# A change to a kernel

A Trainium2 kernel in raw Bass. Each change is traced through the code before it is run; then its result is given, and at the end why.

## The inputs

From the reference program:

~~~python
D_MODEL = 1024
BATCH = 1
SEQ = 512
DEPTH = 2
DEC_BATCH = 8
DEC_SEQ = 16
PAST_LEN = 128
CHUNK = 64
Q_BLOCK = 128
N_EVEN = (DEPTH + 1) // 2
N_ODD = DEPTH // 2
D_FF = ((8 * D_MODEL // 3 + 127) // 128) * 128
EPS = 1e-6
NEG_INF = -1e30
LRU_W = D_MODEL // 2
LRU_BLOCKS = 8
LRU_BLOCK = LRU_W // LRU_BLOCKS
LRU_C = 8.0
CONV_W = 4
FOX_HEADS = 8
FOX_DH = (D_MODEL // 2) // FOX_HEADS
FOX_W = FOX_HEADS * FOX_DH
EVEN_MIX_W = LRU_W + FOX_W
EVEN_PROJ = 2 * LRU_W + 3 * FOX_W + FOX_HEADS
DIFF_HEADS = 8
DIFF_DH = D_MODEL // (2 * DIFF_HEADS)
DIFF_W = DIFF_HEADS * 2 * DIFF_DH
ROT_DIM = DIFF_DH // 4
ROPE_THETA = 500000.0
kernel_name = 'streaming_hybrid_rglru_fox_diffattn_step'
_drawn_inputs = setup_inputs
def setup_inputs(seed: int = 0) -> dict:
    key = jax.random.key(seed)
    ks = jax.random.split(key, 24)
    nrm = jax.random.normal
    f32 = jnp.float32
    u = jax.random.uniform(ks[18], (N_EVEN, LRU_W), f32, 0.9, 0.999)
    s = u ** (1.0 / LRU_C)
    return {
        'x_prompt': nrm(ks[0], (BATCH, SEQ, D_MODEL), f32),
        'x_sample': nrm(ks[1], (DEC_BATCH, DEC_SEQ, D_MODEL), f32),
        'cache_fox_k': nrm(ks[2], (N_EVEN, DEC_BATCH, PAST_LEN, FOX_HEADS, FOX_DH), f32),
        'cache_fox_v': nrm(ks[3], (N_EVEN, DEC_BATCH, PAST_LEN, FOX_HEADS, FOX_DH), f32),
        'cache_fox_logf': jax.nn.log_sigmoid(2.0 + 0.5 * nrm(ks[4], (N_EVEN, DEC_BATCH, PAST_LEN, FOX_HEADS), f32)),
        'state_lru_h': 0.5 * nrm(ks[5], (N_EVEN, DEC_BATCH, LRU_W), f32),
        'state_lru_conv': nrm(ks[6], (N_EVEN, DEC_BATCH, CONV_W - 1, LRU_W), f32),
        'cache_diff_k': nrm(ks[7], (N_ODD, DEC_BATCH, PAST_LEN, DIFF_HEADS, 2 * DIFF_DH), f32),
        'cache_diff_v': nrm(ks[8], (N_ODD, DEC_BATCH, PAST_LEN, DIFF_HEADS, 2 * DIFF_DH), f32),
        'norm_g': 1.0 + 0.05 * nrm(ks[9], (DEPTH, 6, D_MODEL), f32),
        'w_ffn_in': nrm(ks[10], (DEPTH, 2, D_MODEL, 2 * D_FF), f32) * D_MODEL ** -0.5,
        'w_ffn_out': nrm(ks[11], (DEPTH, 2, D_FF, D_MODEL), f32) * D_FF ** -0.5,
        'w_in_even': nrm(ks[12], (N_EVEN, D_MODEL, EVEN_PROJ), f32) * D_MODEL ** -0.5,
        'b_fox_f': 2.0 + 0.5 * nrm(ks[13], (N_EVEN, FOX_HEADS), f32),
        'lru_conv_w': nrm(ks[14], (N_EVEN, CONV_W, LRU_W), f32) * CONV_W ** -0.5,
        'lru_conv_b': 0.01 * nrm(ks[15], (N_EVEN, LRU_W), f32),
        'lru_w_gates': nrm(ks[16], (N_EVEN, LRU_BLOCKS, LRU_BLOCK, 2 * LRU_BLOCK), f32) * LRU_BLOCK ** -0.5,
        'lru_b_gates': 0.01 * nrm(ks[17], (N_EVEN, LRU_BLOCKS, 2 * LRU_BLOCK), f32),
        'lru_lambda': jnp.log(s) - jnp.log1p(-s),
        'w_out_even': nrm(ks[19], (N_EVEN, EVEN_MIX_W, D_MODEL), f32) * EVEN_MIX_W ** -0.5,
        'w_in_odd': nrm(ks[20], (N_ODD, D_MODEL, 3 * DIFF_W), f32) * D_MODEL ** -0.5,
        'diff_lambda': 0.1 * nrm(ks[21], (N_ODD, 4, DIFF_DH), f32),
        'diff_subln_g': 1.0 + 0.05 * nrm(ks[22], (N_ODD, 2 * DIFF_DH), f32),
        'w_out_odd': nrm(ks[23], (N_ODD, DIFF_W, D_MODEL), f32) * DIFF_W ** -0.5,
    }
def setup_inputs(seed=0):
    import zlib
    import numpy as np
    out = dict(_drawn_inputs(seed))
    spreads = {}
    factors = {'lru_b_gates': 8.0}
    for name, (base, spread) in spreads.items():
        noise = np.random.default_rng([zlib.crc32(name.encode()), seed]).standard_normal(out[name].shape)
        drawn = base * np.exp(spread * noise) if base else spread * noise
        out[name] = jnp.asarray(drawn.astype(out[name].dtype))
    for name, factor in factors.items():
        out[name] = (out[name] * factor).astype(out[name].dtype)
    return out
~~~

## The kernel

This version passes the check below. Parts that the changes do not touch are left out, as marked.

~~~python
from contextlib import ExitStack
import concourse.bass as bass
from concourse import mybir
F32 = mybir.dt.float32
F32R = mybir.dt.float32r
ACT = mybir.ActivationFunctionType
ALU = mybir.AluOpType
AX = mybir.AxisListType
P = 128
EPS = 1e-6
D = 1024
KD = D // P
SEQ = 512
NS, TS = 8, 16
PAST = 128
TOK = SEQ + NS * TS
NT = TOK // P
NP = SEQ // P
FF = 2816
KF = FF // P
HALVES = [(0, 384), (384, 256)]
TILES = [(0, 1, 2), (3, 4)]
LW = 512
CL = LW // P
NH = 8
# ... lines 26 to 29 left out
UW = UP + NS * US
CHUNK = 64
NEG = -1e30
LAM_INIT = 0.8 - 0.6 * 2.718281828459045 ** -0.3
BW = 512
SLOT = D + HALVES[0][1]
C_ID, C_UT, C_ONE, C_SL, C_NT, C_NC, C_UB = (i * P for i in (0, 1, 2, 4, 5, 6, 7))
# ... lines 37 to 39 left out
C_ALL = C_NS + TS
# ... lines 41 to 56 left out
RAW = {}
# ... lines 58 to 100 left out
def build_trunk(nc, a, o):
    ctx = ExitStack()
    with ctx:
# ... lines 104 to 108 left out
        def sem(name):
            return ctx.enter_context(nc.semaphore(name))
        BLOCK = HK * HT * 4
# ... lines 112 to 115 left out
        tok = at_byte("tok", 0, [P, NT, D], back=4 * BLOCK)
# ... lines 117 to 124 left out
        arena = at_byte("arena", 12 * NT * D, [P, 3 * NT * D])
        w_apart = at_byte("w_apart", 0, [P, 4 * D], F32R, back=4 * (3 * NT * D - APART_AT))
        scratch = at_byte("scratch", 4 * D, [P, D])
        con = at_byte("con", 4 * C_ALL, [P, C_ALL])
# ... lines 129 to 131 left out
        ps = ctx.enter_context(nc.psum_tensor("ps", [P, 8, 512], F32))
        psf = ps[:, :, :].rearrange("p b n -> p (b n)")
        def view(t, at, *dims):
            n = 1
            for d in dims:
                n *= d
            flat = t[:, at:at + n]
            if len(dims) == 1:
                return flat
            names = "abcd"[:len(dims)]
            return flat.rearrange("p (%s) -> p %s" % (" ".join(names), " ".join(names)),
                                  **{k: d for k, d in zip(names[1:], dims[1:])})
# ... lines 144 to 169 left out
        lgf = view(small, 48, NT, NH)
# ... lines 171 to 176 left out
        cq = view(small, 480, NP, NH)
        h0a = small[:, 320:328]
        s_ss, s_rs = view(small, 144, 3, NH), view(small, 168, 3, NH)
        ratio = small[:, 192:196]
        ident = con[:, C_ID:C_ID + P]
        ones = con[:, C_ONE:C_ONE + P]
# ... lines 183 to 206 left out
        vs, ss_, gs = sem("vector_step"), sem("scalar_step"), sem("pool_step")
# ... lines 208 to 212 left out
        logf_done = sem("logf_done")
        par_ps, par_done = sem("par_ps"), sem("par_done")
        wg_in = sem("wg_in")
# ... lines 216 to 222 stand in the diff
        gz_done, gs_done, ya_done, ya_hi = sem("gz_done"), sem("gs_done"), sem("ya_done"), sem("ya_hi")
        hl_ready, hl_ps, hl_copied = sem("hl_ready"), sem("hl_ps"), sem("hl_copied")
        lru_end = sem("lru_end")
# ... lines 226 to 231 left out
        kt_mm, kt_done = sem("kt_mm"), sem("kt_done")
        qb_done, ssc_mm, smax_done, sp_done = sem("qb_done"), sem("ssc_mm"), sem("smax_done"), sem("sp_done")
        sa_done, sat_mm, sat_done = sem("sa_done"), sem("sat_mm"), sem("sat_done")
        so_mm, so_done, sot_mm, sot_done = sem("so_mm"), sem("so_done"), sem("sot_mm"), sem("sot_done")
        pn_mm, pn_done, sn_mm, sn_done = sem("pn_mm"), sem("pn_done"), sem("sn_mm"), sem("sn_done")
        lam_exp, lam_sum = sem("lam_exp"), sem("lam_sum")
        nc_mm, nc_done = sem("nc_mm"), sem("nc_done")
        qk_mm, s_read, s_ready, p_done, c_done = sem("qk_mm"), sem("s_read"), sem("s_ready"), sem("p_done"), sem("c_done")
        pt_mm, pt_done, pv_mm, o_done = sem("pt_mm"), sem("pt_done"), sem("pv_mm"), sem("o_done")
        sq_done, srs_done = sem("sq_done"), sem("srs_done")
        block = ctx.enter_context(nc.Block())
        u_pad = view(arena, 0, CL, UW)
        gate = view(arena, CL * UW, CL, TOK)
        at = CL * UW + CL * TOK
        vE = view(arena, at, NT, LW)
        qTE = view(arena, at + NT * LW, CL, TOK)
# ... lines 248 to 254 stand in the diff
        nlb = view(arena, at + 192, P)
        lfp_b = view(arena, at + 320, P)
        lgn = view(arena, at + 448, NT, NH)
        hl_rows = view(arena, at + 488, LW)
        prow = view(arena, 16 * TOK, LW)
        wf_raw = view(arena, 16 * TOK + LW, KD, NH)
        lam_in = view(arena, 16 * TOK + 576, 4, DH)
        lam_pr = view(arena, 16 * TOK + 832, 2, DH)
# ... lines 263 to 265 left out
        hl = view(scratch, LW, CL, P)
        vO = view(arena, 0, NT, D)
        qTO = view(arena, NT * D, KD, TOK)
        kTO = view(arena, 2 * NT * D, KD, TOK)
        rot = [view(att, 640 * i, NT, 2 * NH, 8) for i in range(4)]
        sub_g = small[:, 124:125]
        negc = view(scratch, 0, 2, 512)
# ... lines 273 to 282 left out
        ones3 = con[:, C_ONE:C_ONE + 2 * P]
        cosb = view(con, C_COS, NT, 8)
        sinb = view(con, C_SIN, NT, 8)
        def bank(b, n=512, at=0):
            return ps[:, b, at:at + n]
        def pair_bank(c, which, half, w):
            return bank(4 * (c % 2) + 2 * half + which, w)
        M_BANK = [2, 0, 4, 6, 2]
# ... lines 291 to 294 left out
        def sp_unit(sp, u, it, src):
            b, _, prev = RAW[u]
# ... lines 297 to 376 left out
        def _(sp):
# ... lines 378 to 396 left out
        def raw_wait(eng, u, it):
            b, count, _ = RAW[u]
# ... lines 399 to 418 left out
        def act_hi_b(act, u, it, k, g, free=True):
            act_hi(act, u, it, D, free)
            hi, _ = w_slot(u, it, D + HALVES[g][1])
# ... lines 422 to 429 left out
        def late_slot(u0, k, n=None):
# ... lines 431 to 437 left out
            cols = slice(at0, at0 + D) if n is None else slice(at0 + n * BW, at0 + (n + 1) * BW)
# ... lines 439 to 443 left out
        def act_hi_late(act, u0, k):
# ... lines 445 to 448 left out
            wh, _, hh, _ = late_slot(u0, k)
# ... lines 450 to 501 left out
        def dve_first_sums(dve, f, j):
# ... lines 503 to 508 left out
            nc.vector.tensor_tensor(a21, a21, a22, ALU.add).then_inc(s1_done, 1)
# ... lines 510 to 559 left out
        def dve_after(dve, f, i):
# ... lines 561 to 563 left out
            if name == "P2":
                dve.wait_ge(p1_done, g + 1)
                dve.wait_ge(prod_mm, done_of(f, "P2", j))
                nc.vector.tensor_tensor(p1, p1, bank(b2, HT), ALU.add).then_inc(c11_done, 1)
            elif name == "P7":
                dve.wait_ge(u3_done, g + 1)
                nc.vector.tensor_tensor(u3, u3, bank(b5, HT), ALU.add).then_inc(c22_done, 1)
# ... lines 571 to 574 left out
            elif name == "P3":
                dve.wait_ge(u2_done, g + 1)
                dve.wait_ge(prod_mm, done_of(f, "P3", j))
                nc.vector.tensor_tensor(u2, u2, bank(b5, HT), ALU.add).then_inc(c12_done, 1)
# ... lines 579 to 821 left out
        def pe_row_unit(pe, u, it, k, lhs, tiles, start, stop, before=None, done=None):
            pe.wait_ge(lo_done, reg(slot_no(u) + 1, it, 2))
            wh, wl = w_slot(u, it, D)
            for t in tiles:
# ... lines 826 to 828 left out
                for n in range(2):
                    dst, cols = bank(M_BANK[t] + n), slice(n * BW, (n + 1) * BW)
# ... lines 831 to 862 left out
        def mix_operands(u0):
            def operands(k, t, n):
                hi, lo = w_slot(u0 + k, None, D)
                cols = slice(n * BW, (n + 1) * BW)
# ... lines 867 to 918 left out
        def sq_m(act, p, t):
            m_ready(act, p, t)
            square_after(act, ss_m_done, 5 * p + t + 1)
            nc.scalar.activation(scratch[:, :], m_tile(t), ACT.Square, accum_out=ss_m[:, t:t + 1]).then_inc(ss_m_done, 1)
        def sq_x(act, p, t):
# ... lines 924 to 928 left out
            nc.scalar.activation(scratch[:, :], x[:, t, :], ACT.Square, accum_out=ss_x[:, t:t + 1]).then_inc(ss_x_done, 1)
# ... lines 930 to 977 left out
        def pool_norm(pool, p):
            def inv(t, src, dst, ready, count, done, step):
                pool.wait_ge(ready, count)
                nc.gpsimd.tensor_scalar(vtmp[:, t:t + 1], src[:, t:t + 1], 1.0 / (D * step * step), EPS / (step * step),
                                        ALU.mult, ALU.add).then_inc(gs, 1)
                pool_count[0] += 1
                pool.wait_ge(gs, pool_count[0])
# ... lines 985 to 992 left out
        def post_gain(dve, p, t):
# ... lines 994 to 996 left out
            nc.vector.tensor_tensor(tok[:, t, :], m_tile(t), gain[:, 0, :], ALU.mult).then_inc(m_out, 1)
        def post_add(dve, p, t):
            dve.wait_ge(rs_m_done, 5 * p + t + 1)
            dve.wait_ge(m_out, 5 * p + t + 1)
            nc.vector.scalar_tensor_tensor(x[:, t, :], tok[:, t, :], rs_m[:, t:t + 1], x[:, t, :],
                                           ALU.mult, ALU.add).then_inc(x_done, 1)
# ... lines 1003 to 1054 left out
        def dve_norm_start(dve):
# ... lines 1056 to 1059 left out
            nc.vector.tensor_reduce(lamc[:, 0:2], lam_pr, AX.X, ALU.add).then_inc(lam_sum, 1)
# ... lines 1061 to 1096 left out
        def pe_turn_y(pe, j):
            t, b = Y_TURN[j]
            pe.wait_ge(tok_ready, READY["yO"] + (t + 1) % NT + 1)
            if j == 0:
                pe.wait_ge(p_done, 2 * NSTEP)
            elif j == 1:
                pe.wait_ge(pt_done, 2 * NSTEP)
            elif j == 2:
                pe.wait_ge(o_done, 2 * NSTEP)
# ... lines 1106 to 1152 left out
        vcount, scount, pool_count = [0], [0], [0]
        def link(dve, ins):
            vcount[0] += 1
            ins.then_inc(vs, 1)
            dve.wait_ge(vs, vcount[0])
        def slink(act, ins):
            scount[0] += 1
            ins.then_inc(ss_, 1)
# ... lines 1161 to 1247 left out
        def dve_pairs(dve, k):
            dve.wait_ge(rope_done, k + 1)
            nc.vector.tensor_copy(scratch[:, :].rearrange("p (m h d) -> p m h d", m=2, d=DH),
                                  tok[:, NP, :].rearrange("p (h m d) -> p m h d", m=2, d=DH)).then_inc(pairs_done, 1)
# ... lines 1252 to 1254 left out
        def pe_mix_out(pe, name, p, y):
            u = UNITS[name]
            def free(t):
# ... lines 1258 to 1261 left out
                elif t == 1:
                    pe.wait_ge(s_read, NSTEP)
                else:
                    pe.wait_ge(o_done, NSTEP)
# ... lines 1266 to 1281 left out
        def act_mix_second(act, name, odd):
            act.wait_ge(pv_mm, NSTEP * (odd + 1))
# ... lines 1284 to 1316 left out
        def pe_sample(pe, odd):
# ... lines 1318 to 1320 left out
            def keys(s):
                g = NS * odd + s
                pe.wait_ge(kc_in[s % 2], 16 * ((NS // 2 + 2 * (s // 2 + 1)) if odd else s // 2 + 1))
                if g:
                    pe.wait_ge(kt_done, g)
# ... lines 1326 to 1328 left out
            def scores(s):
                g = NS * odd + s
                pe.wait_ge(kt_done, g + 1)
# ... lines 1332 to 1346 left out
            def turn(s):
# ... lines 1348 to 1351 left out
                nc.tensor.transpose(bank(7, P), sa[:, 0:P], ident).then_inc(sat_mm, 1)
                if s == NS - 1:
                    nc.tensor.transpose(bank(6, P), sa[:, P:2 * P], ident).then_inc(pn_mm, 1)
# ... lines 1355 to 1366 left out
            if not odd:
                pe.wait_ge(cq_done, 1)
# ... lines 1369 to 1380 left out
        def pe_sample_own(pe, odd):
            _, v, n = kv(odd)
# ... lines 1383 to 1390 left out
        def pe_sample_turn(pe, odd):
            _, _, n = kv(odd)
# ... lines 1393 to 1397 left out
        def act_sample(act, odd):
            kT, v, n = kv(odd)
            sp_, sat = s_sp[odd], s_sat[odd]
            def keys(s):
# ... lines 1402 to 1407 left out
                nc.scalar.activation(kts[s % 2][:, 0:n, 0:PAST], psf[:, 0:n * P].rearrange("p (c t) -> p c t", t=PAST),
                                     ACT.Copy).then_inc(kt_done, 1)
# ... lines 1410 to 1434 left out
        def dve_sample_prepare(dve, odd):
            if not odd:
                dve.wait_ge(lf_in, 16)
                link(dve, nc.vector.tensor_scalar(nlb.rearrange("p (h q) -> p h q", q=TS),
                                                  lgf[:, NP, :].unsqueeze(2).to_broadcast([P, NH, TS]),
                                                  -1.0, None, ALU.mult))
                for i in range(2):
                    nc.vector.memset(kts[i][:, CL, :], 0.0)
                    nc.vector.memset(kts[i][:, CL + 1, PAST:], 0.0)
                    nc.vector.tensor_copy(kts[i][:, CL + 1, 0:PAST], con[:, C_SL:C_SL + PAST])
            link(dve, nc.vector.memset(qbd, 0.0) if odd else nc.vector.memset(qbd[:, 0:CL * P + P], 0.0))
        def dve_sample(dve, odd):
            kT, v, n = kv(odd)
            qT = qTO if odd else qTE
            sp_, sa = s_sp[odd], s_sa[odd]
            m = 1 + odd
            ot = view(scratch, 0, n, P)
            def fill(s):
                g, q0 = NS * odd + s, SEQ + TS * s
# ... lines 1454 to 1462 left out
                else:
# ... lines 1464 to 1468 left out
                    nc.vector.tensor_tensor(prod.rearrange("p (h q) -> p h q", q=TS),
                                            lgf[:, NP, :].unsqueeze(2).to_broadcast([P, NH, TS]),
                                            con[:, C_UB + TS * s:C_UB + TS * (s + 1)].unsqueeze(1).to_broadcast([P, NH, TS]),
                                            ALU.mult)
                    nc.vector.tensor_copy(lfp_b.rearrange("p (h q) -> p h q", q=TS),
                                          lfp[:, s, :].unsqueeze(2).to_broadcast([P, NH, TS]))
                    nc.vector.tensor_copy(kts[s % 2][:, CL, PAST:], con[:, C_UB + TS * s:C_UB + TS * (s + 1)])
# ... lines 1476 to 1483 left out
            def normalize(s):
# ... lines 1485 to 1489 left out
                mine = sa[:, P + TS * s:P + TS * (s + 1)]
                if odd:
                    link(dve, nc.vector.tensor_scalar(sp_[:, 1, :], sp_[:, 1, :], rinv[:, 1, j:j + 1], lamc[:, 1:2],
                                                      ALU.mult, ALU.mult))
                    nc.vector.scalar_tensor_tensor(sa[:, 0:P], sp_[:, 0, 0:P], rinv[:, 0, j:j + 1], sp_[:, 1, 0:P],
                                                   ALU.mult, ALU.add)
                    nc.vector.scalar_tensor_tensor(mine, sp_[:, 0, P:P + TS], rinv[:, 0, j:j + 1], sp_[:, 1, P:P + TS],
                                                   ALU.mult, ALU.add).then_inc(sa_done, 1)
                else:
                    nc.vector.tensor_scalar(sa[:, 0:P], sp_[:, 0, 0:P], rinv[:, 0, j:j + 1], None, ALU.mult)
                    nc.vector.tensor_scalar(mine, sp_[:, 0, P:P + TS], rinv[:, 0, j:j + 1], None,
                                            ALU.mult).then_inc(sa_done, 1)
            def out(s):
# ... lines 1503 to 1506 left out
                else:
                    for j in range(2):
                        oc = nc.vector.tensor_copy(ot[64 * j:64 * j + 64, :, TS * s:TS * (s + 1)],
                                                   ps[64 * j:64 * j + 64, 4, 0:P]
# ... lines 1511 to 1514 left out
            for s in range(NS):
                softmax(s)
                if s + 1 < NS:
                    fill(s + 1)
                if s:
                    out(s - 1)
                normalize(s)
                if not odd and s < CL:
                    dve.wait_ge(ya_hi, s + 1)
                    nc.vector.tensor_tensor(xT_lo[:, s, :], gate[:, s, :], xT_hi[:, s, :].bitcast(F32),
                                            ALU.subtract).then_inc(lru_end, 1)
            dve.wait_ge(pn_mm, odd + 1)
            mine = con[:, C_UB:C_UB + P].rearrange("p (s q) -> p s q", q=TS)[:, :, TS - 1]
            nc.vector.tensor_tensor(view(att, PN_AT[odd], NH, NS, TS),
                                    bank(6, P).rearrange("p (h q) -> p h q", q=TS).unsqueeze(2).to_broadcast([P, NH, NS, TS]),
                                    mine.unsqueeze(1).unsqueeze(3).to_broadcast([P, NH, NS, TS]), ALU.mult).then_inc(pn_done, 1)
            out(NS - 1)
        def dve_sample_own(dve, odd):
            n = kv(odd)[2]
            ot = view(scratch, 0, n, P)
# ... lines 1535 to 1537 left out
            if odd:
                nc.vector.tensor_tensor(ot, ot, psf[:, at0:at0 + D].rearrange("p (h x) -> p h x", x=P),
                                        ALU.add).then_inc(sn_done, 1)
            else:
                for j in range(2):
                    rows = slice(64 * j, 64 * j + 64)
                    oc = nc.vector.tensor_tensor(ot[rows], ot[rows], psf[rows, at0:at0 + D]
                                                 .rearrange("p (c e x) -> p c e x", c=CL, e=2)[:, :, j, :], ALU.add)
                oc.then_inc(sn_done, 1)
        def dve_sample_rows(dve, odd):
# ... lines 1548 to 1552 left out
            dst = tok[:, NP, :] if odd else tok[:, NP, LW:D]
            nc.vector.tensor_copy(dst, psf[:, at0:at0 + n * P]).then_inc(sot_done, 1)
        def steps(odd):
            if odd:
                return [(i * NH + h, i, h) for i in range(NP) for h in range(NH)]
            return [(h * NP + i, i, h) for h in range(NH) for i in range(NP)]
        NSTEP = NP * NH
        BEHIND = (3, 2)
        def sc_bank(n, odd):
            return 2 * (n % 2) if odd else (0, 1, 7)[n % 3]
        def pe_prompt(pe, odd):
            st = steps(odd)
            g0 = NSTEP * odd
            d = BEHIND[odd]
# ... lines 1567 to 1574 stand in the diff
                    g = g0 + n
                    w = (i + 1) * P
                    if n == 0 and not odd:
                        pe.wait_ge(pn_done, 1)
                    if n == 2 and not odd:
                        pe.wait_ge(hl_copied, 1)
                    if not odd:
# ... lines 1582 to 1584 left out
                            pe.wait_ge(s_read, g - 2)
                        c, pb = h // 2, 64 * (h % 2)
                        mm = nc.tensor.matmul(bank(sc_bank(n, odd), w), qTE[pb:pb + 64, c, i * P:(i + 1) * P],
                                              kTE[pb:pb + 64, c, 0:w], start=True, stop=True)
                    else:
# ... lines 1590 to 1597 stand in the diff
                    if n == 1:
                        pe_sample_own(pe, odd)
                    if n == 2:
                        pe_sample_turn(pe, odd)
                if d <= j < NSTEP + d:
                    n, i, h = st[j - d]
# ... lines 1604 to 1609 left out
                    for kb in range(i + 1):
                        mm = nc.tensor.transpose(bank(b, P, kb * P), src[:, kb * P:(kb + 1) * P], ident)
                    mm.then_inc(pt_mm, 1)
                if j > d:
                    n, i, h = st[j - d - 1]
                    g = g0 + n
                    pe.wait_ge(pt_done, g + 1)
                    if n >= 2:
                        pe.wait_ge(o_done, g - 1)
                    elif n == 0:
                        pe.wait_ge(sot_done, odd + 1)
# ... lines 1621 to 1624 left out
                    for kb in range(i + 1):
                        mm = nc.tensor.matmul(bank(b, w), pt[:, kb, :], v[:, kb, h * w:(h + 1) * w],
                                              start=(kb == 0), stop=(kb == i))
                    mm.then_inc(pv_mm, 1)
        def act_prompt(act, odd):
            st = steps(odd)
            g0 = NSTEP * odd
            d = BEHIND[odd]
            def sums(h):
                act.wait_ge(nc_mm, h + 1)
                if h >= 2:
                    act.wait_ge(s_read, NP * (h - 1))
                elif h == 1:
                    act.wait_ge(sot_done, 1)
                nc.scalar.activation(negc[:, (h + 1) % 2, :], bank(6), ACT.Copy).then_inc(nc_done, 1)
            for j in range(NSTEP + d + (2 if odd else 0)):
                if not odd and j == 0:
                    sums(0)
                if j < NSTEP - NP and not odd and st[j][1] == NP - 1:
                    sums(st[j][2] + 1)
                if d <= j < NSTEP + d:
                    n, i, h = st[j - d]
# ... lines 1647 to 1654 left out
                if j < NSTEP:
                    n, i, h = st[j]
# ... lines 1657 to 1660 left out
                    if odd:
                        if n >= 3:
                            act.wait_ge(pt_mm, g - 2)
                        elif n == 2:
                            act.wait_ge(sn_mm, 2)
                        for m in range(2):
                            e = nc.scalar.activation(pO[:, n % 3, m, 0:w], bank(sc_bank(n, odd) + m, w), ACT.Exp,
                                                     bias=rneg[:, m, r], accum_out=rsum[:, m, r])
                    else:
                        e = nc.scalar.activation(stE[:, n % 4, 0:w], stE[:, n % 4, 0:w], ACT.Exp,
                                                 bias=rneg[:, 0, r], accum_out=rsum[:, 0, r])
# ... lines 1672 to 1684 stand in the diff
            def scores(n, i, h):
                g, w = g0 + n, (i + 1) * P
                r = slice(n % 4, n % 4 + 1)
# ... lines 1688 to 1696 stand in the diff
                if i == 0:
                    dve.wait_ge(nc_done, h + 1)
                if n >= 4:
                    dve.wait_ge(pt_mm, g - 3)
                s_t = stE[:, n % 4, :]
                nc.vector.scalar_tensor_tensor(s_t[:, 0:w], bank(sc_bank(n, odd), w), cq[:, i, h:h + 1],
                                               negc[:, (h + 1) % 2, 0:w], ALU.add, ALU.add).then_inc(s_read, 1)
                dve.wait_ge(s_read, g + 1)
                link(dve, nc.vector.tensor_tensor(s_t[:, i * P:w], s_t[:, i * P:w], con[:, C_NT:C_NT + P], ALU.add))
                nc.vector.tensor_reduce(rneg[:, 0, r], s_t[:, 0:w], AX.X, ALU.max, negate=True).then_inc(s_ready, 1)
            def combine(n, i, h):
# ... lines 1708 to 1710 left out
                if not odd:
                    if n >= 4:
                        dve.wait_ge(o_done, g - 3)
# ... lines 1714 to 1716 left out
                link(dve, nc.vector.reciprocal(rinv[:, :, r], rsum[:, :, r]))
                link(dve, nc.vector.tensor_scalar(ratio[:, r], rsum[:, 0, r], rinv[:, 1, r], lamc[:, 1:2], ALU.mult, ALU.mult))
                nc.vector.scalar_tensor_tensor(p1, p2, ratio[:, r], p1, ALU.mult, ALU.add).then_inc(c_done, 1)
            def out(n, i, h):
                g = g0 + n
                dve.wait_ge(pv_mm, g + 1)
                if odd:
                    nc.vector.tensor_scalar(tok[:, i, h * P:(h + 1) * P], bank(6 + n % 2, P), rinv[:, 0, n % 4:n % 4 + 1],
                                            None, ALU.mult).then_inc(o_done, 1)
                else:
                    dve.wait_ge(c_done, g + 1)
# ... lines 1728 to 1733 stand in the diff
            for j in range(NSTEP + d + 1):
                if j < NSTEP:
                    scores(*st[j])
# ... lines 1737 to 1740 left out
                if 1 <= j <= NSTEP:
                    combine(*st[j - 1])
                if j > d:
                    out(*st[j - d - 1])
                if j == 12:
                    dve_mix_unit(dve, UNITS["OO" if odd else "EO"])
                if odd and j == 13:
                    dve_subnorm(dve, NP)
                if odd and j > 10 and j % NH == 6:
# ... lines 1750 to 1762 stand in the diff
                sq.then_inc(sq_done, 1)
# ... lines 1764 to 1770 stand in the diff
                if k >= 3:
                    pool.wait_ge(tok_ready, READY["yO"] + k - 1)
                nc.gpsimd.tensor_tensor(s_rs[:, row, :], s_ss[:, row, :], nhalf.to_broadcast([P, NH]), ALU.pow).then_inc(srs_done, 1)
        def dve_subnorm(dve, t):
            k = (t + 1) % NT
            dve.wait_ge(srs_done, k + 1)
            heads = tok[:, t, :].rearrange("p (h d) -> p h d", d=P)
            nc.vector.tensor_tensor(heads, heads, s_rs[:, norm_row(t), :].unsqueeze(2).to_broadcast([P, NH, P]),
                                    ALU.mult).then_inc(tok_ready, 1)
        def lru_u(c, j):
            return (u_pad[:, c, j:j + SEQ],
                    u_pad[:, c, UP:UW].rearrange("p (s x) -> p s x", x=US)[:, :, j:j + TS])
        def samples(t):
            return t[:, SEQ:TOK].rearrange("p (s x) -> p s x", x=TS)
        def dve_even_pairs(dve):
# ... lines 1786 to 1790 left out
            for c in range(CL):
# ... lines 1792 to 1794 left out
                for half in range(2):
                    at0, w = HALVES[half]
                    half_ready(dve, u0, c0, c, None, 0, half)
                    wp = min(at0 + w, SEQ) - at0
# ... lines 1799 to 1822 left out
        def pe_forget(pe):
            pe.wait_ge(wf_lo_done, 1)
            for half, (at0, w) in enumerate(HALVES):
                for k in range(KD):
                    for j, xt in enumerate((xT_lo, xT_hi)):
                        mm = nc.tensor.matmul(ps[0:2 * NH, 5 + half, 0:w], wf[:, k, :], xt[:, k, at0:at0 + w],
                                              start=(k == 0 and j == 0), stop=(k == KD - 1 and j == 1))
            mm.then_inc(f_mm, 1)
        def act_forget(act):
            act.wait_ge(f_mm, 1)
            for half, (at0, w) in enumerate(HALVES):
                nc.scalar.activation(f_rows[:, at0:at0 + w], ps[0:2 * NH, 5 + half, 0:w], ACT.Copy).then_inc(f_out, 1)
        def pe_forget_turn(pe):
            pe.wait_ge(f_out, 2)
            for t in range(NT):
                mm = nc.tensor.transpose(bank(7, 2 * NH, t * 2 * NH), f_rows[:, t * P:(t + 1) * P],
                                         con[0:2 * NH, C_ID:C_ID + 2 * NH])
            mm.then_inc(ft_mm, 1)
# ... lines 1841 to 1853 stand in the diff
            logits = lsz[:, 0:NT * NH].rearrange("p (t h) -> p t h", h=NH)
            parts = bank(7, NT * 2 * NH).rearrange("p (t j h) -> p t j h", j=2, h=NH)
            link(dve, nc.vector.tensor_tensor(logits, parts[:, :, 1, :], bfb.unsqueeze(1).to_broadcast([P, NT, NH]), ALU.add))
            nc.vector.tensor_tensor(logits, logits, parts[:, :, 0, :], ALU.add)
            link(dve, nc.vector.tensor_copy(lsz[:, NT * NH:].unsqueeze(2), par[:, :, R_LAM:R_LAM + 1]))
            link(dve, nc.vector.tensor_scalar(lst1, lsz, -1.0, None, ALU.mult))
            nc.vector.tensor_tensor(lst1, lsz, lst1, ALU.max).then_inc(e_abs, 1)
            dve.wait_ge(e_exp, 1)
            link(dve, nc.vector.tensor_scalar(lst1, lst2, 2.0, None, ALU.add))
            link(dve, nc.vector.reciprocal(lst1, lst1))
            link(dve, nc.vector.tensor_tensor(lst1, lst2, lst1, ALU.mult))
            link(dve, nc.vector.tensor_tensor(lst3, lst1, lst1, ALU.mult))
            link(dve, nc.vector.tensor_scalar(lst2, lst3, 1.0 / 17, None, ALU.mult))
            for k in range(15, 1, -2):
                link(dve, nc.vector.scalar_tensor_tensor(lst2, lst2, 1.0 / k, lst3, ALU.add, ALU.mult))
            nc.vector.tensor_scalar(lst3, lsz, 0.0, None, ALU.min)
            link(dve, nc.vector.scalar_tensor_tensor(lst2, lst2, 1.0, lst1, ALU.add, ALU.mult))
            link(dve, nc.vector.scalar_tensor_tensor(ls_all, lst2, -2.0, lst3, ALU.mult, ALU.add))
            nc.vector.tensor_scalar(cl_a, ls_all[:, NT * NH:], 8.0, None, ALU.mult)
            nc.vector.tensor_scalar(cl_t, ls_all[:, NT * NH:], -8.0, None, ALU.mult)
            nc.vector.tensor_scalar(lgn, lgf, -1.0, None, ALU.mult).then_inc(logf_done, 1)
        LRU_AT = [(4, 5, 6), (7, 10, 11), (12, 13, 14), (15, 18, 19)]
        K_AT, Q_AT = 20, 22
        def dve_conv(dve, c):
            up, us = lru_u(c, 0)
            cp, cs = conv_u[:, c, 0:SEQ], samples(conv_u[:, c, :])
            w0, b0 = par[:, c, R_CW:R_CW + 1], par[:, c, R_CB:R_CB + 1]
            nc.vector.tensor_scalar(cp, up, w0, b0, ALU.mult, ALU.add)
# ... lines 1882 to 1911 left out
        def pe_between(pe, m):
# ... lines 1913 to 1919 left out
            if m == K_AT:
                pe.wait_ge(i_done, CL)
                pe_cumulate(pe)
                pe.wait_ge(t_out, 5)
# ... lines 1924 to 1930 stand in the diff
        def act_lru(act, c, step):
            if step == 0:
                act.wait_ge(gate_mm, c + 1)
# ... lines 1934 to 1939 left out
            elif step == 1:
# ... lines 1941 to 1949 left out
        def act_even_blocks(act):
            act_forget(act)
            dests = [(lambda t: tok[:, t, LW:D], 1.0), (lambda t: tok[:, t, 0:LW], DH ** -0.5),
# ... lines 1953 to 1966 left out
        def dve_even_blocks(dve):
            link(dve, nc.vector.memset(hl, 0.0))
            for m in range(3, 3 * KD):
                dve_lo(dve, UNITS["ET"] + m, None, BW).then_inc(lo_done, 1)
                if m == 3:
                    dve_forget(dve)
                for c in range(CL):
                    for step in range(3):
# ... lines 1975 to 1990 stand in the diff
            g_c = gelu_g[:, c, :]
            if step == 0:
                dve.wait_ge(i_done, c + 1)
                dve.wait_ge(conv_done, c + 1)
                link(dve, nc.vector.tensor_tensor(i_c, i_c, conv_u[:, c, :], ALU.mult))
                dve.wait_ge(gs_done, c + 1)
                link(dve, nc.vector.tensor_tensor(g_c, g_c, gate[:, c, :], ALU.mult))
            elif step == 1:
                dve.wait_ge(t_done, c + 1)
                d_c = conv_u[:, c, :]
                link(dve, nc.vector.tensor_scalar(d_c, t_c, 1.0, None, ALU.add))
                link(dve, nc.vector.reciprocal(d_c, d_c))
# ... lines 2003 to 2005 left out
                link(dve, nc.vector.tensor_tensor(h0a.unsqueeze(2), first_a, par[:, c, R_H0:R_H0 + NS].unsqueeze(2), ALU.mult))
                link(dve, nc.vector.memset(first_a, 0.0))
                nc.vector.tensor_copy(hl[:, c, 9:12], u_pad[:, c, SEQ:UP])
                nc.vector.tensor_copy(hl[:, c, 12:36].rearrange("p (s x) -> p s x", x=CW - 1),
                                      u_pad[:, c, UP:UW].rearrange("p (s x) -> p s x", x=US)[:, :, TS:US])
            else:
                dve.wait_ge(m_done, c + 1)
                first_b = samples(i_c)[:, :, 0:1]
                link(dve, nc.vector.tensor_tensor(i_c, i_c, t_c, ALU.mult))
                link(dve, nc.vector.tensor_tensor(first_b, first_b, h0a.unsqueeze(2), ALU.add))
                link(dve, nc.vector.tensor_tensor_scan(t_c, r_c, i_c, 0.0, ALU.mult, ALU.add))
                nc.vector.tensor_copy(hl[:, c, 0:1], t_c[:, SEQ - 1:SEQ])
                nc.vector.tensor_copy(hl[:, c, 1:9].unsqueeze(2), samples(t_c)[:, :, TS - 1:TS]).then_inc(hl_ready, 1)
# ... lines 2019 to 2024 left out
        def rope(dve, k):
# ... lines 2026 to 2034 left out
            nc.vector.tensor_tensor(x2, rot[2], rot[3], ALU.add).then_inc(rope_done, 1)
# ... lines 2036 to 2039 left out
        def _(act):
            act.dma_start(con[:, :], a["consts"]).then_inc(con_in, 16)
# ... lines 2042 to 2049 left out
            nc.scalar.activation(hl_rows[0:64, :], ps[0:64, 7, :], ACT.Copy).then_inc(hl_copied, 1)
# ... lines 2051 to 2073 left out
        def _(dve):
# ... lines 2075 to 2112 left out
        def _(pe):
# ... lines 2114 to 2151 left out
        def _(pool):
            pool_gain_pre(pool, 0)
            nc.gpsimd.memset(nhalf, -0.5).then_inc(gs, 1)
            pool_count[0] += 1
            pool.wait_ge(gs, pool_count[0])
# ... lines 2157 to 2174 left out
            nc.gpsimd.memset(w_gate, 0.0).then_inc(gs, 1)
            pool_count[0] += 1
            pool.wait_ge(gs, pool_count[0])
# ... lines 2178 to 2183 left out
            def store(name, tile, done):
                pool.dma_start(o["p_" + name][0, 0].rearrange("(t p) h d -> p t (h d)", p=P), tile[:, 0:NP, :])\
                    .then_inc(done, 16)
                pool.dma_start(o["s_" + name][0].rearrange("s t h d -> (s t) (h d)"), tile[:, NP, :]).then_inc(done, 16)
# ... lines 2188 to 2192 left out
            pool.dma_start(o["p_fox_logf"][0, 0].rearrange("(t p) h -> p t h", p=P), lgf[:, 0:NP, :]).then_inc(out_sem2, 16)
            pool.dma_start(o["s_fox_logf"][0].rearrange("s t h -> (s t) h"), lgf[:, NP, :]).then_inc(out_sem2, 16)
# ... lines 2195 to 2205 left out
            pool.dma_start(sub_g, a["diff_subln_g"][0].unsqueeze(1)).then_inc(subg_in, 16)
# ... lines 2207 to 2244 left out
def kernel(**inputs):
# ... lines 2246 to 2249 left out
    arrays, ins, outs = {}, {}, {}
    for name, v in [(n, inputs[n]) for n in _INS] + [("consts", _constants())]:
        v = _np.ascontiguousarray(v)
        arrays["in_" + name] = v
        ins[name] = nc.dram_tensor("in_" + name, v.shape, F32, kind="ExternalInput").ap()
    for name, shape in _OUTS:
        outs[name] = nc.dram_tensor("out_" + name, shape, F32, kind="ExternalOutput").ap()
# ... lines 2257 to 2259 left out
~~~

## The check

Each version is built for the chip and then run in the instruction-level simulator with its race detector on. The run must end, and the outputs must be finite and agree with the reference within bounds. A version can fail by a data race, a semaphore race, a deadlock, NaN or inf, wrong values, a read of memory that it has not written, or a refusal by the build. The simulator fills memory that was never written with NaN and refuses most reads of bytes that still belong to an earlier tile.

## Change 1, to the kernel above

~~~diff
--- before.py
+++ after.py
@@ -216,7 +216,6 @@
         wf_hi_done, wf_lo_done = sem("wf_hi_done"), sem("wf_lo_done")
         e_abs, e_exp = sem("e_abs"), sem("e_exp")
         cq_mm, cq_done = sem("cq_mm"), sem("cq_done")
-        lg_ps, cum_done = sem("lg_ps"), sem("cum_done")
         conv_done, gate_mm = sem("conv_done"), sem("gate_mm")
         r_done, i_done, a_done, t_done = sem("r_done"), sem("i_done"), sem("a_done"), sem("t_done")
         m2_done, m_done = sem("m2_done"), sem("m_done")
@@ -248,7 +247,6 @@
         kTE = view(arena, at + 2 * NT * LW, CL, TOK)
         at += 3 * NT * LW
         w_gate = view(arena, at, CL, 2, P)
-        c_rows = view(arena, at, SEQ)[0:NH, :]
         at += 2 * CL * P
         lfp = view(arena, at, NS, NH)
         prod = view(arena, at + 64, P)
@@ -1567,8 +1565,12 @@
             def sums(h):
                 if h:
                     pe.wait_ge(nc_done, h)
-                nc.tensor.matmul(bank(6), con[0:NH, C_ID + h:C_ID + h + 1].to_broadcast([NH, P]), c_rows,
-                                 start=True, stop=True).then_inc(nc_mm, 1)
+                for kb in range(NP):
+                    for b in range(kb + 1):
+                        mm = nc.tensor.matmul(bank(6, P, kb * P), lgn[:, b, h:h + 1].to_broadcast([P, P]),
+                                              con[:, C_UT:C_UT + P] if b == kb else ones,
+                                              start=(b == 0), stop=(b == kb))
+                mm.then_inc(nc_mm, 1)
             for j in range(NSTEP + d + 1):
                 if j < NSTEP:
                     n, i, h = st[j]
@@ -1590,8 +1592,12 @@
                         if n >= 2:
                             pe.wait_ge(p_done, g - 1)
                         for m in range(2):
-                            mm = nc.tensor.matmul(bank(sc_bank(n, odd) + m, w), qTO[64 * m:64 * m + 64, h, i * P:(i + 1) * P],
-                                                  kTO[64 * m:64 * m + 64, h, 0:w], start=True, stop=True)
+                            nc.tensor.matmul(bank(sc_bank(n, odd) + m, w - CHUNK), qTO[64 * m:64 * m + 64, h, i * P:(i + 1) * P],
+                                             kTO[64 * m:64 * m + 64, h, 0:w - CHUNK], start=True, stop=True)
+                        for m in range(2):
+                            mm = nc.tensor.matmul(ps[CHUNK:P, sc_bank(n, odd) + m, w - CHUNK:w],
+                                                  qTO[64 * m:64 * m + 64, h, i * P + CHUNK:(i + 1) * P],
+                                                  kTO[64 * m:64 * m + 64, h, w - CHUNK:w], start=True, stop=True)
                     mm.then_inc(qk_mm, 1)
                     if not odd and i == NP - 2 and h + 1 < NH:
                         sums(h + 1)
@@ -1672,13 +1678,8 @@
                     e.then_inc(p_done, 1)
                 if j == 12:
                     act_mix_first(act, "OO" if odd else "EO")
-                if odd and 3 <= j < NH + 3:
-                    if j == 3:
-                        act.wait_ge(sot_done, 2)
-                    act_square_head(act, NP, j - 3)
-                if odd and j >= d + 2:
-                    _, i, h = st[j - d - 2]
-                    act_square_head(act, i, h)
+                if odd and j >= d + 2 and st[j - d - 2][1] == NP - 1 and st[j - d - 2][2] >= NH - LAST_HEADS:
+                    act_square_head(act, NP - 1, st[j - d - 2][2])
         def dve_prompt(dve, odd):
             st = steps(odd)
             g0 = NSTEP * odd
@@ -1688,9 +1689,6 @@
                 dve.wait_ge(qk_mm, g + 1)
                 if odd:
                     b = sc_bank(n, odd)
-                    both = ps[0:CHUNK, b:b + 2, i * P + CHUNK:w]
-                    link(dve, nc.vector.tensor_tensor(both, both, con[0:CHUNK, C_NC + CHUNK:C_NC + P].unsqueeze(1)
-                                                      .to_broadcast([CHUNK, 2, P - CHUNK]), ALU.add))
                     nc.vector.tensor_reduce(rneg[:, :, r], ps[:, b:b + 2, 0:w], AX.X, ALU.max,
                                             negate=True).then_inc(s_ready, 1)
                     return
@@ -1728,6 +1726,12 @@
                     nc.vector.tensor_scalar(tok[:, i, LW + h * DH:LW + (h + 1) * DH], bank(4 + n % 2, DH),
                                             rinv[:, 0, n % 4:n % 4 + 1], None, ALU.mult).then_inc(o_done, 1)
             if odd:
+                dve.wait_ge(kt_done, 2 * NS)
+                hidden = ps[0:CHUNK, 0:4, :].rearrange("p b (t n) -> p b t n", n=P)[:, :, :, CHUNK:P]
+                for b in range(4):
+                    mask = nc.vector.tensor_copy(hidden[:, b], con[0:CHUNK, C_NC + CHUNK:C_NC + P].unsqueeze(1)
+                                                 .to_broadcast([CHUNK, NP, P - CHUNK]))
+                link(dve, mask)
                 dve.wait_ge(subg_in, 16)
                 nc.vector.tensor_scalar(sub_g, sub_g, 1.0 - LAM_INIT, None, ALU.mult).then_inc(subg_done, 1)
             d = BEHIND[odd]
@@ -1750,13 +1754,30 @@
                     dve_subnorm(dve, j // NH - 1)
         def norm_row(t):
             return t % 2 if t < NP else 2
+        LAST_HEADS = 2
+        def pool_link(pool, ins):
+            pool_count[0] += 1
+            ins.then_inc(gs, 1)
+            pool.wait_ge(gs, pool_count[0])
+        def pool_squares(pool, t):
+            heads = NH - LAST_HEADS if t == NP - 1 else NH
+            if t < NP:
+                pool.wait_ge(o_done, NSTEP + t * NH + heads)
+            else:
+                pool.wait_ge(sot_done, 2)
+            sq = scratch[:, 0:heads * P].rearrange("p (h d) -> p h d", d=P)
+            mine = tok[:, t, 0:heads * P].rearrange("p (h d) -> p h d", d=P)
+            pool_link(pool, nc.gpsimd.tensor_tensor(sq, mine, mine, ALU.mult))
+            w = P // 2
+            while w > 1:
+                pool_link(pool, nc.gpsimd.tensor_tensor(sq[:, :, 0:w], sq[:, :, 0:w], sq[:, :, w:2 * w], ALU.add))
+                w //= 2
+            last = nc.gpsimd.tensor_tensor(s_ss[:, norm_row(t), 0:heads].unsqueeze(2), sq[:, :, 0:1], sq[:, :, 1:2], ALU.add)
+            pool_link(pool, last)
         def act_square_head(act, t, h):
             row = norm_row(t)
-            if t < NP:
-                act.wait_ge(o_done, NSTEP + t * NH + h + 1)
-                if t >= 2 and h == 0:
-                    act.wait_ge(srs_done, t)
-            at0 = (h if t < NP else (h + 4) % NH) * P
+            act.wait_ge(o_done, NSTEP + t * NH + h + 1)
+            at0 = h * P
             sq = nc.scalar.activation(scratch[:, at0:at0 + P], tok[:, t, h * P:(h + 1) * P], ACT.Square,
                                       accum_out=s_ss[:, row, h:h + 1])
             if h == NH - 1:
@@ -1764,7 +1785,9 @@
         def pool_subnorm(pool):
             for k in range(NT):
                 row = norm_row((k + NP) % NT)
-                pool.wait_ge(sq_done, k + 1)
+                pool_squares(pool, (k + NP) % NT)
+                if k == NT - 1:
+                    pool.wait_ge(sq_done, 1)
                 nc.gpsimd.tensor_scalar(s_ss[:, row, :], s_ss[:, row, :], 1.0 / P, EPS, ALU.mult, ALU.add).then_inc(gs, 1)
                 pool_count[0] += 1
                 pool.wait_ge(gs, pool_count[0])
@@ -1841,13 +1864,9 @@
         def pe_cumulate(pe):
             pe.wait_ge(logf_done, 1)
             for i in range(NP):
-                mm = nc.tensor.transpose(ps[0:NH, 7, i * P:(i + 1) * P], lgn[:, i, :], ident)
-            mm.then_inc(lg_ps, 1)
-        def pe_cumulate_turn(pe):
-            pe.wait_ge(cum_done, 1)
-            for i in range(NP):
-                mm = nc.tensor.transpose(bank(7, NH, 64 + i * NH), c_rows[:, i * P:(i + 1) * P],
-                                         con[0:NH, C_ID:C_ID + NH])
+                for b in range(i + 1):
+                    mm = nc.tensor.matmul(bank(7, NH, 64 + i * NH), con[:, C_UT:C_UT + P] if b == i else ones,
+                                          lgf[:, b, :], start=(b == 0), stop=(b == i))
             mm.then_inc(cq_mm, 1)
         def dve_forget(dve):
             dve.wait_ge(ft_mm, 1)
@@ -1924,7 +1943,6 @@
                 for t in range(NT):
                     pe_tr(pe, t, tok[:, t, LW:D])
             if m == Q_AT:
-                pe_cumulate_turn(pe)
                 pe.wait_ge(t_out, 10)
                 for t in range(NT):
                     pe_tr(pe, NT + t, tok[:, t, 0:LW])
@@ -1975,16 +1993,12 @@
                         if LRU_AT[c][step] == m:
                             dve_lru(dve, c, step)
                 if m == K_AT + 2:
-                    dve.wait_ge(lg_ps, 1)
-                    nc.vector.tensor_tensor_scan(c_rows, con[0:NH, C_ONE:C_ONE + 1].to_broadcast([NH, SEQ]),
-                                                 ps[0:NH, 7, :], 0.0, ALU.mult, ALU.add).then_inc(cum_done, 1)
+                    dve.wait_ge(cq_mm, 1)
+                    nc.vector.tensor_copy(cq, bank(7, NP * NH, 64).rearrange("p (t h) -> p t h", h=NH)).then_inc(cq_done, 1)
                     dve.wait_ge(ya_done, CL)
                     for t in range(NT):
                         dve_tr(dve, t, tile_of(kTE, t))
                     dve_sample_prepare(dve, 0)
-            dve.wait_ge(cq_mm, 1)
-            nc.vector.tensor_scalar(cq, bank(7, NP * NH, 64).rearrange("p (t h) -> p t h", h=NH),
-                                    -1.0, None, ALU.mult).then_inc(cq_done, 1)
             for t in range(NT):
                 dve_tr(dve, NT + t, tile_of(qTE, t))
         def dve_lru(dve, c, step):
~~~

### Trace

1. The hunks in order.
- Semaphores `lg_ps` and `cum_done` are dropped.
- `c_rows`, which lay over `w_gate`, is dropped.
- `sums(h)` builds the bank 6 row from `lgn` with ten matmuls per head.
- Odd scores become two matmuls per map, in banks 0 to 3.
- ACT squares only heads 6 and 7 of tile 3.
- The per-step mask add on PSUM goes. A one-time mask copy into banks 0 to 3 comes in.
- Pool gains `pool_squares` on `scratch`, `tok` and `s_ss`. `act_square_head` loses its `srs_done` wait, and `sq_done` now counts to 1.
- `pe_cumulate` forms `cq` directly in bank 7. `pe_cumulate_turn` goes, and the DVE read of `cq` moves to m = 22.

2. Is the sign of `cq` kept? Before, it was minus the running sum of `lgn`, so plus the running sum of `lgf`. Now the lhsT is `con[:, C_UT:C_UT + P]` or `ones`, the rhs is `lgf[:, b, :]`, and the result is copied with no sign. With UT upper triangular, out[m] sums k <= m, and earlier blocks add whole sums. For i = 0 there is one matmul; for i = 3 there are four, with start at b = 0. The groups are consecutive in bank 7, so a later start clears only bits, as the Trainium skill's PSUM page says, and the finished columns keep their data. `logf_done` rides on the `lgn` write, which follows the linked write of `ls_all`. The sign agrees.

3. Is `sums` right? lhsT `lgn[:, b, h:h+1]` broadcast against UT gives, on every row, the sum over k <= n of `lgn`, which is what `c_rows` held. Blocks kb = 0..3 use 1, 2, 3 and 4 matmuls, and `nc_mm` rises once, on the last. `nc_done` still guards bank 6.

4. Does `lgn` live long enough? It sits at `at + 448`, 40 words, ending where `hl_rows` starts at 488; `lfp`, `prod`, `nlb` and `lfp_b` end at 448. Taking UW as 667, `w_gate` begins at 12908 and `lgn` at 14380. The layout of `w_apart` depends on a hidden `APART_AT`. If that 4096-word tile covered `lgn` inside a 15360-word arena, it would start at or below 11264 and so cover the old `c_rows` too, which lived until the same last `sums`. That closes this.

5. Does the earlier `cq_done` weaken a wait? PE waits on it in `pe_sample`. It used to follow `dve_sample_prepare` and now precedes it. Score matmuls need the q fill, which DVE issues after the prepare, and `qb_done` exists for that; its wait is in left-out lines. The bank 7 read itself is still ordered by `cq_done`. The new `cq_mm` wait at m = 22 needs only PE's work at m = 20, so there is no cycle there.

6. Are the Pool squares right? For k = 0, t = 4: Pool waits `sot_done` 2, by which time `ot` in `scratch` has been turned. Squares, then adds at w = 64, 32, ..., 2, then the final add of columns 0 and 1: a full 128 sum, with every step linked. For t = 0 it waits `o_done` 40; for t = 3, 32 + 24 + 6 = 62, then `sq_done` 1.

7. Can ACT's writes to `scratch` columns 768 to 1023 meet Pool's t = 2 work, which uses all eight heads? ACT head 6 waits `o_done` 32 + 24 + 7 = 63, which DVE raises at j = 33. At j = 30 DVE ran `dve_subnorm(dve, 2)`, which waits `srs_done` 4, raised after Pool finished t = 2. So ACT is ordered behind it. For t = 3 Pool uses columns 0 to 767 and `s_ss` heads 0 to 5, disjoint from ACT's. The removed `srs_done` wait is covered.

8. Do the split scores give the right values? For i = 0, w = 128: the first matmul writes all rows, columns 0 to 63; the second writes rows 64 to 127, columns 64 to 127. Rows 0 to 63 of columns 64 to 127 keep the mask. For i = 2, w = 384: columns 0 to 319, then rows 64 up at 320 to 383; the mask of tile 2 is intact, as `steps(1)` has i ascending. At i = 3 the tile 3 mask is likewise unspoiled. m = 0 and m = 1 use different banks, so two row tiles never share one. Exp of -1e30 gives zero. Values hold if the mask lands first; the reduce is later on DVE, behind the wait in `link(dve, mask)`, so it does.

9. Is the mask write ordered against PE? DVE writes `ps[0:CHUNK, 0:4, :]`, banks 0 to 3, quadrants 0 and 1, after `dve.wait_ge(kt_done, 2 * NS)`. That orders it behind the key copies. On the PE side, the odd branch has `if n >= 2: pe.wait_ge(p_done, g - 1)`; for n = 0 and n = 1 there is no wait, since the `pn_done` and `hl_copied` waits say `not odd`. So n = 0 writes banks 0 and 1, and n = 1 banks 2 and 3, on all 128 rows.

10. Does anything tell PE that the mask is done? `link(dve, mask)` raises only `vs`, waited on by DVE. The next DVE signal is `subg_done`, which has no printed PE waiter. PE's last handshakes with DVE in the sample phase, such as `sa_done`, come before DVE's `pn_done` product, `out(NS - 1)` and the four mask copies. PE can therefore be in the n = 0 matmuls while DVE copies into banks 0 and 1. Lines between `pe_sample` and `pe_prompt` are left out, and no printed PE wait serves there.

11. Do disjoint bytes save it? At n = 0 the bytes are disjoint, and the i = 1 overwrite of tile 0's mask comes after `p_done`. But the PSUM page says a TensorE write and a VectorE write in one bank and quadrant collide even at disjoint columns, and that the guard must go by bank. PE's first matmul covers quadrants 0 and 1, the mask's own. This is an unordered bank conflict.

12. Weighing: arithmetic, the Pool tree, `scratch` and the `cq` path close. The fault left is step 9's mask copy against the first two odd score steps. It would show as a bank conflict if the detector judges by bank, and would pass if only bytes are compared. The forecast is a data race, with real doubt on that point.

Verdict before the run: it fails with a data race (chance of passing: 42 in 100).

### Result

The version failed with a data race.

~~~text
PsumBankConflict: PSUM bank conflict (core 0): DVE WRITE(ps) and the earlier PE WRITE(ps) both use PSUM bank 0, partitions 0-31, and nothing orders them: the earlier instruction is PE instruction #9914 and engine DVE is only synchronized with PE instructions through #9913.
Prior Instruction I-22938 :  PE Matmult out=[dt.float32@ps_set:[[4096, 128], [1, 64]]] in=[dt.float32@arena_60_set+10240:[[15360, 64], [1, 64]], dt.float32@arena_60_set+5120:[[15360, 64], [1, 128]]] start_tensor_calc=True stop_tensor_calc=True tile_size=(64, 128) tile_position=(0, 0) 
Current Instruction I-10830 : DVE TensorCopy wait:S[kt_done]>=16 out=[dt.float32@ps_set+64:[[4096, 64], [128, 4], [1, 64]]] in=[dt.float32@con_63_set+832:[[1120, 64], [0, 4], [1, 64]]] 
~~~

## Trying a fix

Steps 9 to 11 found this fault. DVE TensorCopy I-10830 is the mask copy, and its wait is `kt_done` 16. PE I-22938, instruction 9914, is the score matmul of n = 0, m = 0 in bank 0. DVE is synchronized only through 9913, and PE waits on no mask signal.

~~~diff
--- before.py
+++ after.py
@@ -217,4 +217,5 @@
         e_abs, e_exp = sem("e_abs"), sem("e_exp")
         cq_mm, cq_done = sem("cq_mm"), sem("cq_done")
+        mask_done = sem("mask_done")
         conv_done, gate_mm = sem("conv_done"), sem("gate_mm")
         r_done, i_done, a_done, t_done = sem("r_done"), sem("i_done"), sem("a_done"), sem("t_done")
@@ -1592,4 +1593,6 @@
                         if n >= 2:
                             pe.wait_ge(p_done, g - 1)
+                        elif n == 0:
+                            pe.wait_ge(mask_done, 1)
                         for m in range(2):
                             nc.tensor.matmul(bank(sc_bank(n, odd) + m, w - CHUNK), qTO[64 * m:64 * m + 64, h, i * P:(i + 1) * P],
@@ -1732,5 +1735,6 @@
                     mask = nc.vector.tensor_copy(hidden[:, b], con[0:CHUNK, C_NC + CHUNK:C_NC + P].unsqueeze(1)
                                                  .to_broadcast([CHUNK, NP, P - CHUNK]))
-                link(dve, mask)
+                mask.then_inc(mask_done, 1)
+                dve.wait_ge(mask_done, 1)
                 dve.wait_ge(subg_in, 16)
                 nc.vector.tensor_scalar(sub_g, sub_g, 1.0 - LAM_INIT, None, ALU.mult).then_inc(subg_done, 1)
~~~

PE now starts the first odd score matmul only after the last of the four mask copies, which also covers n = 1 in banks 2 and 3. A cycle is unlikely: the message shows DVE synchronized through 9913, just before 9914, so the mask needs nothing later from PE. One semaphore is added where the change dropped two. The main doubt is a fault hidden behind this one, such as Pool's squares in `scratch` against ACT's later use of it. Chance of passing: 77 in 100.

The patched version passed the check.

The pass confirms that waiting for the mask copies orders them before PE's odd score matmuls, and that the wait closes no cycle. The patch cures the fault and keeps the one-time mask. It gives up the overlap of n = 0 and n = 1 with the end of DVE's sample work and the copies. The separate effect of the `dve.wait_ge(mask_done, 1)` line is not shown, and the patched version was not run on a chip.

## Why change 1 failed

The rule is that of the Trainium skill's PSUM page: a TensorE write and a VectorE write are kept apart by bank and 32-partition quadrant, not by address. In the kernel before the change, DVE's mask add followed `dve.wait_ge(qk_mm, g + 1)`, so it came after the score matmuls of its own step. A run on the chip can be harmed if the two writes overlap in time: the PSUM page says colliding writes are mostly dropped and raise an error, disjoint columns included.

The trace in hindsight. Steps 9 and 10 found the unordered pair and step 11 the rule by bank and quadrant. The result settles step 12's doubt: for a TensorE write and a VectorE write in PSUM, the detector judges by bank and partition quadrant, not bytes. Step 8's "Rows 0 to 63 of columns 64 to 127 keep the mask" is said of i = 0 and holds there; the i + 1 step's first matmul later overwrites tile i's mask on all rows, as wanted. Steps 5 and 10 leaned on left-out lines, and step 4 on an assumed UW and a hidden `APART_AT`; the patched version passed with those parts of the change in place.

To carry over. When a per-step PSUM write that followed a matmul's semaphore is replaced by a one-time write ahead of the loop, check that a wait orders it against the first trips' matmuls, on one side or the other, by bank and quadrant rather than by bytes.
